# A change to a kernel

A Trainium2 kernel in Tile. Each change is traced through the code before it is run; then its result is given, and at the end why.

## The inputs

From the reference program:

~~~python
D_MODEL = 2048
BATCH = 1
SEQ = 256
DEPTH = 2
N_A_LAYERS = DEPTH // 2
N_B_LAYERS = DEPTH - N_A_LAYERS
PLE_DIM = 256
FFN_DIM = -(-8 * D_MODEL // (3 * 256)) * 256
GMLP_CHUNK = 128
GMLP_WIDTH = D_MODEL
GMLP_GROUP_DIM = 128
GMLP_GROUPS = GMLP_WIDTH // GMLP_GROUP_DIM
HEAD_DIM = 128
N_HEADS = D_MODEL // HEAD_DIM
N_KV_GROUPS = 2
HEADS_PER_GROUP = N_HEADS // N_KV_GROUPS
N_BRANCH = 3
CMP_BLOCK = 32
CMP_STRIDE = 16
CMP_HIDDEN = 256
SLC_BLOCK = 64
N_SELECT = 16
WINDOW = 512
Q_BLOCK = 128
N_BUCKETS = 32
MAX_DISTANCE = 128
EPS = 1e-6
NEG_INF = -1e30
kernel_name = 'hybrid_gmlp_nsa_yoco_trunk'
~~~

The reference program's inputs, by name, type and shape:

~~~text
x: float32 [1, 256, 2048]
p: float32 [2, 1, 256, 256]
norm_mix: float32 [2, 2048]
norm_ffn: float32 [2, 2048]
norm_ple: float32 [2, 2048]
a_w_in: float32 [1, 2048, 4096]
a_norm_v: float32 [1, 2048]
a_w_s: float32 [1, 16, 128, 128]
a_b_s: float32 [1, 16, 128]
a_w_out: float32 [1, 2048, 2048]
kv_norm: float32 [2048]
kv_w: float32 [2048, 1536]
k_norm: float32 [3, 128]
cmp_pe_k: float32 [32, 128]
cmp_pe_v: float32 [32, 128]
cmp_wk1: float32 [4096, 256]
cmp_wk2: float32 [256, 128]
cmp_wv1: float32 [4096, 256]
cmp_wv2: float32 [256, 128]
b_w_in: float32 [1, 2048, 2096]
b_q_norm: float32 [1, 128]
b_w_out: float32 [1, 2048, 2048]
rel_bias: float32 [32, 16]
ffn_w_in: float32 [2, 2048, 11264]
ffn_w_out: float32 [2, 5632, 2048]
ple_w: float32 [2, 256, 2048]
ple_gate: float32 [2, 2048, 2048]
~~~

## The kernel

This version passes the check below. Parts that the changes do not touch are left out, as marked.

~~~python
import math
from contextlib import ExitStack
import concourse.bass as bass
import concourse.tile as tile
from concourse import mybir
from concourse.masks import make_identity
from concourse._compat import with_exitstack
F32 = mybir.dt.float32
F32R = mybir.dt.float32r
AF = mybir.ActivationFunctionType
ALU = mybir.AluOpType
AX = mybir.AxisListType
D = 2048
SEQ = 256
TT = 2
P = 128
KD = D // P
FFN = 5632
KF = FFN // P
NC = 512
NCH = D // NC
FCH = FFN // NC
H = 16
HD = 128
G = 2
NB = 32
PLE = 256
EPS = 1e-6
NEG = -1e30
KT = 2
RW = 528
BC = 32
SCALE = HD ** -0.5
Q_CHUNKS = [(0, 3, 432, 48), (3, 4, 512, 0), (7, 3, 384, 0), (10, 3, 384, 0), (13, 3, 384, 0)]
PLAN = {
    "v1": " |  |  | x0 | x1 | sq0 sq1 | sq2 sq3 rs | v0",
    "ple": "e0 x0 | e1 x1 | pj | ",
    "kvc": "e2 | e3 | x2 | x3 |  |  |  | ",
    "kv0": "cT0 |  | kb0 | kb1 | cT1 kb2 | kb3 | kb4 | kb5",
    "kv1": "kb6 | kT0 kb7 | vb0 | kh vb1 | kk vb2 | vb3 | | vb4",
    "q0": "kt vb5 | kT1 | vb6 | vb7 |  | vh | vv | ",
    "q3": " |  |  | qT0 | s0 | s1 | t0 | s2",
    "q7": "t1 |  | v1 qT3 | t2 s3 |  | s4 | t3 | s5",
    "q10": "v3 t4 | s6 | t5 | qT7 | s7 | v5 t6 | s8 | t7",
    "q13": " | s9 | v7 t8 | qT10 | t9 s10 |  | s11 | v9 t10",
    "bo": "s12 | t11 |  | v11 t12 | qT13 | s13 | s14 | t13 | s15 | v13 t14 | t15 | v15",
}
PK_GAIN = 0
PK_KN = 7 * KD
PK_QN = PK_KN + 3
PK_PE = PK_QN + 1
PK_BS = PK_PE + 64
PK_ANY = PK_BS + 16
PK_W = PK_ANY + 1
G_MIX0, G_FFN0, G_PLE0, G_KV, G_MIX1, G_FFN1, G_PLE1 = range(7)
NPAIR = KD // 2
class Pairs:
    def __init__(self, seven, later):
        self.seven, self.later = seven, later
        self.num = [3 if j in seven else 5 if j in later else 2 for j in range(NPAIR)]
        self.off = [sum(self.num[:j]) for j in range(NPAIR)]
        assert sum(self.num) <= EX_N
    def of_unit(self, c):
        return self.seven + tuple(j for j in self.later if c >= self.later[j])
EX_N = 28
FFN_PAIRS = Pairs((2, 4, 6), {0: 2, 1: 3, 5: 1})
PLE_PAIRS = Pairs((), {3: 0, 5: 0, 7: 0})
@with_exitstack
def trunk_kernel(ctx: ExitStack, tc: tile.TileContext, a: dict, out: bass.AP):
    nc = tc.nc
    const = ctx.enter_context(tc.tile_pool(name="const", bufs=1))
    act_p = ctx.enter_context(tc.tile_pool(name="actp", bufs=1))
    tp = ctx.enter_context(tc.tile_pool(name="tp", bufs=2))
    sm = ctx.enter_context(tc.tile_pool(name="sm", bufs=2))
    ps_acc = ctx.enter_context(tc.tile_pool(name="ps_acc", bufs=4, space=bass.MemoryType.PSUM))
    gen = {}
    def open_gen(wide):
        if gen:
            gen["stack"].close()
        gen["stack"] = ctx.enter_context(ExitStack())
        gen["pool"] = gen["stack"].enter_context(
            tc.tile_pool(name="ps_two" if wide else "ps_gen", bufs=2 if wide else 4, space=bass.MemoryType.PSUM))
    open_gen(False)
    dram = ctx.enter_context(tc.tile_pool(name="dram", bufs=1, space=bass.MemoryType.DRAM))
    ident = const.tile([P, P], F32, name="ident")
    make_identity(nc, ident)
    pk = const.tile([P, PK_W + 8], F32, name="pk")
    for c0, c1 in ((0, KD), (KD, PK_W)):
        nc.scalar.dma_start(pk[:, c0:c1], a["pk"][:, c0:c1])
    neg_half = const.tile([P, 16], F32, name="neg_half")
    nc.vector.memset(neg_half, -0.5)
    xp = ctx.enter_context(tc.tile_pool(name="xp", bufs=1, reuse_waits="tile"))
    cur = {}
    def new_x():
        cur["x"] = xp.tile([P, TT, D], F32, tag="x", name="x_sb")
    new_x()
    nc.scalar.activation(neg_half[:, 8:], neg_half[:, :8], AF.Copy)
    def gain(which, k):
        c = PK_GAIN + which * KD + k
        return pk[:, c:c + 1]
    def f32v(t):
        return t.bitcast(F32)
    def split(hi, lo, src, scale=None):
        if scale is None:
            nc.scalar.activation(hi, src, AF.Copy)
            nc.vector.tensor_tensor(lo, src, f32v(hi), ALU.subtract)
        else:
            nc.scalar.activation(hi, src, AF.Copy, scale=scale)
            nc.vector.scalar_tensor_tensor(lo, src, scale, f32v(hi), op0=ALU.mult, op1=ALU.subtract)
    def mm3(ps, lh, ll, rh, rl, start, stop):
        nc.tensor.matmul(ps, lh, rh, start=start, stop=False)
        nc.tensor.matmul(ps, lh, rl, start=False, stop=False)
        nc.tensor.matmul(ps, ll, rh, start=False, stop=stop)
    def open_stream(wide):
        cur["sb"] = es = ExitStack()
        cur["kt"] = 2 * KT if wide else KT
        cur["nblk"] = cur["nw"] = 0
        cur["four"] = cur["want_four"] = False
        for nm in ("raw", "wh", "wl"):
            cur[nm] = es.enter_context(tc.tile_pool(name="w_" + nm, bufs=2 if wide else 4, reuse_waits="tile"))
        cur["third"] = es.enter_context(tc.tile_pool(name="w_third", bufs=1, reuse_waits="tile")) if wide else None
        return es
    def wtile(nm, dt, i):
        pool = cur["third"] if cur["third"] is not None and i % 3 == 0 else cur[nm]
        return pool.tile([P, cur["kt"] * NC], dt, tag=nm, name=nm)
    def acc_bank(nm):
        return ps_acc.tile([P, NC], F32, tag="acc", name=nm)
    def gen_bank(nm):
        return gen["pool"].tile([P, NC], F32, tag="gen", name=nm)
    def two_banks(nm):
        return gen["pool"].tile([P, 2 * NC], F32, tag="two", name=nm)
    def rsqrt_mean(dst, ss, n):
        w = ss.shape[-1]
        ms = sm.tile([P, 16], F32, tag="ms", name="ms")
        pr = ss.shape[0]
        nc.vector.tensor_scalar(ms[:pr, :w], ss, 1.0 / n, EPS, op0=ALU.mult, op1=ALU.add)
        nc.gpsimd.tensor_tensor(dst, ms[:pr, :w], neg_half[:pr, :w], ALU.pow)
    last_load = [None]
    def wraw(src, off, kt, n, parts=1):
        i = cur["nblk"]
        cur["nblk"] += 1
        raw = wtile("raw", F32, i)
        sz = P * kt * n
        if parts > 1:
            for i in range(parts):
                f = slice(i * kt * n // parts, (i + 1) * kt * n // parts)
                last_load[0] = nc.sync.dma_start(raw[:, f], src[off:off + sz].rearrange("(p f) -> p f", p=P)[:, f])
            return raw
        last_load[0] = nc.sync.dma_start(
            raw[:, :kt * n].rearrange("p (b f) -> p b f", f=KT * n),
            src[off:off + sz].rearrange("(b p f) -> p b f", p=P, f=KT * n))
        return raw
    def wpair():
        n = 4 if cur["four"] else 3
        if cur["nw"] % n == 0:
            cur["four"], cur["nw"] = cur["want_four"], 0
        i = cur["nw"]
        cur["nw"] += 1
        if cur["four"]:
            if i % 4 == 0:
                w4 = xp.tile([P, 2, D], F32R, tag="x", name="w4")
                return w4[:, 0, :], w4[:, 1, :]
            i = i % 4 - 1
        return wtile("wh", F32R, i), wtile("wl", F32R, i)
    def wblock(src, off, n, kt=KT, parts=1, gains=None):
        raw = wraw(src, off, kt, n, parts)
        wh, wl = wpair()
        if gains is not None:
            for j in range(kt):
                f = slice(j * n, (j + 1) * n)
                split(wh[:, f], wl[:, f], raw[:, f], gain(gains[0], gains[1] + j))
            return wh, wl
        for i in range(parts):
            f = slice(i * kt * n // parts, (i + 1) * kt * n // parts)
            split(wh[:, f], wl[:, f], raw[:, f])
        return wh, wl
    def gemm_acc(nm):
        return [acc_bank(f"{nm}_{t}") for t in range(TT)]
    def gemm_blocks(accs, acth, actl, src, off, n, nk, parts=1, which=None, extra=None):
        def block(kb, kt):
            pieces = parts if kb == 0 else 1
            wh, wl = wblock(src, off + kb * P * n, n, kt, pieces, None if which is None else (which, kb))
            order = [(t, j) for t in range(TT) for j in range(kt)]
            for t, j in order if pieces == 1 else sorted(order, key=lambda tj: tj[1]):
                cs = slice(t * P, (t + 1) * P)
                k = kb + j
                if extra and (k, t) in extra[2]:
                    form = [ex[:, extra[2][k, t], :] for ex in extra[:2]]
                else:
                    form = acth[:, k, cs], actl[:, k, cs]
                mm3(accs[t][:, :n], form[0], form[1],
                    wh[:, j * n:(j + 1) * n], wl[:, j * n:(j + 1) * n],
                    start=(k == 0), stop=(k == nk - 1))
        return [lambda kb=kb: block(kb, min(cur["kt"], nk - kb)) for kb in range(0, nk, cur["kt"])]
    todo = {}
    def weave(blocks, plan=None):
        plan = plan.split("|") if plan else [""] * len(blocks)
        assert len(plan) == len(blocks)
        for blk, names in zip(blocks, plan):
            blk()
            for nm in names.split():
                todo.pop(nm)()
    def gemm(nm, acth, actl, src, off, n, nk, plan=None, which=None):
        accs = gemm_acc(nm)
        weave(gemm_blocks(accs, acth, actl, src, off, n, nk, which=which), plan)
        return accs
    def big_pair(tag, nm):
        hi = act_p.tile([P, KD, SEQ], F32R, tag=tag + "h", name=nm + "h")
        lo = act_p.tile([P, KD, SEQ], F32R, tag=tag + "l", name=nm + "l")
        return hi, lo
    def x_chunk_stats(ss, c):
        for t in range(TT):
            junk = tp.tile([P, NC], F32, tag="t1", name="junk")
            nc.scalar.activation(junk, cur["x"][:, t, c * NC:(c + 1) * NC], AF.Square,
                                 accum_out=ss[:, t, c:c + 1])
# ... lines 216 to 228 left out
    def new_forms(pool, nm, tag):
        return big_pair(tag, nm) + (pool.tile([P, EX_N, P], F32R, tag="exh", name="exh", align_bytes=512),
                                    pool.tile([P, EX_N, P], F32R, tag="exl", name="exl", align_bytes=512))
    def x_chunk_forms(dst, which, c, pairs=FFN_PAIRS):
        hi, lo, exh, exl = dst
        for j in (2 * c, 2 * c + 1):
# ... lines 235 to 240 left out
            f = tp.tile([P, 8, P], F32, tag="t2", name="f")
# ... lines 242 to 247 left out
            else:
# ... lines 249 to 254 left out
                a0, a1, b0, b1 = (f[:, i, :] for i in range(4))
                s2, s4 = (f[:, 2 + ne + i, :] for i in range(2))
                nc.vector.scalar_tensor_tensor(a1, a1, -1.0, b1, op0=ALU.mult, op1=ALU.subtract)
                nc.vector.scalar_tensor_tensor(s2, a1, -1.0, a0, op0=ALU.mult, op1=ALU.subtract)
                nc.vector.tensor_tensor(s4, b0, s2, ALU.subtract)
            split(hi[:, k:k + 2, :].rearrange("p k s -> p (k s)"), lo[:, k:k + 2, :].rearrange("p k s -> p (k s)"),
                  f[:, 0:4, :].rearrange("p f s -> p (f s)"))
            split(exh[:, e:e + ne, :], exl[:, e:e + ne, :], f[:, 4:4 + ne, :])
    def new_ss():
        return sm.tile([P, TT, NCH], F32, tag="ss", name="ss")
    def finish_rstd(ss):
        tot = sm.tile([P, TT], F32, tag="tot", name="tot")
        nc.vector.tensor_reduce(tot, ss, axis=AX.X, op=ALU.add)
        r = sm.tile([P, TT], F32, tag="rstd", name="rstd")
        rsqrt_mean(r, tot, D)
        return r
    def add_to_x(accs, c):
        for t in range(TT):
            xs = cur["x"][:, t, c * NC:(c + 1) * NC]
            nc.vector.tensor_tensor(xs, accs[t], xs, ALU.add)
    def mid_T(dst, k0, src):
        hi, lo = dst
        for kk in range(0, 4, 2):
            pt = gen_bank("mT")
            for j in range(2):
                for t in range(TT):
                    nc.tensor.transpose(pt[:, j * SEQ + t * P:j * SEQ + (t + 1) * P],
                                        src[:, t, (kk + j) * P:(kk + j + 1) * P], ident)
            dsth = hi[:, k0 + kk:k0 + kk + 2, :].rearrange("p k s -> p (k s)")
            dstl = lo[:, k0 + kk:k0 + kk + 2, :].rearrange("p k s -> p (k s)")
            split(dsth, dstl, pt)
    xd = dram.tile([P, TT, D], F32, name="xd")
    def spill_x(c):
        cs = slice(c * NC, (c + 1) * NC)
        nc.gpsimd.dma_start(xd[:, :, cs], cur["x"][:, :, cs])
    CH_D = D * NC
    open_stream(False)
    hT = big_pair("h", "hA")
    def load_xT(kk, parts=1):
        xt = tp.tile([P, KT * SEQ], F32, tag="t0", name="xt")
        for i in range(parts):
            f = slice(i * KT * SEQ // parts, (i + 1) * KT * SEQ // parts)
            nc.sync.dma_start(xt[:, f], a["xT"][:, kk * SEQ:(kk + KT) * SEQ][:, f])
        for j in range(KT):
            split(hT[0][:, kk + j, :], hT[1][:, kk + j, :], xt[:, j * SEQ:(j + 1) * SEQ],
                  gain(G_MIX0, kk + j))
    def load_x(t):
        with tc.issue_after(last_load[0].ins):
            nc.sync.dma_start(cur["x"][:, t, :], a["x"][t * P:(t + 1) * P, :])
    bias_rep = dram.tile([BC, H, RW], F32, name="bias_rep")
    def load_bias():
        both = tp.tile([33, RW + H], F32, tag="t1", name="tbl")
        oh, tbl = both[:, :RW], both[:, RW:]
        nc.vector.memset(tbl, 1.0)
        with tc.issue_after(last_load[0].ins):
            nc.sync.dma_start(tbl[:NB, :], a["rel"])
            nc.sync.dma_start(oh, a["onehot"])
        return tbl, oh
    def prepare_bias(tbl, oh):
        rt = tp.tile([H, RW], F32, tag="t0", name="rt")
        for hs in (slice(0, RW // 2), slice(RW // 2, RW)):
            pr = gen_bank("pr")
            nc.tensor.matmul(pr[:H, :RW // 2], tbl, oh[:, hs], start=True, stop=True)
            nc.vector.tensor_copy(rt[:, hs], pr[:H, :RW // 2])
        d0 = dram.tile([H, RW], F32, name="d0")
        nc.sync.dma_start(d0, rt)
        d0v = d0[:, :]
        nc.sync.dma_start(bias_rep, bass.AP(tensor=d0v.tensor, offset=d0v.offset,
                                            ap=[[0, BC], [RW, H], [1, RW]]))
    with ExitStack() as actx:
        ap_ = actx.enter_context(tc.tile_pool(name="ap", bufs=1))
        v_sb = ap_.tile([P, TT, D], F32, name="v_sb")
        gv = ap_.tile([P, D], F32, name="gv")
# ... lines 328 to 330 left out
        def v_out(c, accs):
            for t in range(TT):
                vs = v_sb[:, t, c * NC:(c + 1) * NC]
                nc.scalar.activation(vs, accs[t], AF.Gelu_apprx_tanh, scale=rs[0][:, t:t + 1])
                junk = tp.tile([P, NC], F32, tag="t1", name="junk")
                nc.scalar.activation(junk, vs, AF.Square, accum_out=ssv[:, t, c:c + 1])
# ... lines 337 to 339 left out
        for b, blk in enumerate(blks):
            blk()
            if b + 1 < len(blks):
                load_xT((b + 1) * KT)
        todo["x0"], todo["x1"] = lambda: load_x(0), lambda: load_x(1)
        for cc in range(NCH):
            todo[f"sq{cc}"] = lambda cc=cc: x_chunk_stats(ss, cc)
        todo["rs"] = lambda: rs.append(finish_rstd(ss))
        todo["v0"] = lambda: v_out(0, accs0)
        accs = gemm("v1", hT[0], hT[1], a["a_w_in"], (NCH + 1) * CH_D, NC, KD, PLAN["v1"])
        v_out(1, accs)
        with tc.issue_after(last_load[0].ins):
# ... lines 352 to 359 left out
        for c in range(NCH):
            accs = gemm(f"u{c}", hT[0], hT[1], a["a_w_in"], c * CH_D, NC, KD)
            u = tp.tile([P, TT, NC], F32, tag="t0", name="u")
            for t in range(TT):
                nc.scalar.activation(u[:, t, :], accs[t], AF.Gelu_apprx_tanh, scale=rs[:, t:t + 1])
            ws = ap_.tile([P, 4, P], F32, tag="ws", name="ws", bufs=2)
# ... lines 366 to 369 left out
            wsh = ap_.tile([P, 4, P], F32R, tag="wsh", name="wsh", bufs=2)
            wsl = ap_.tile([P, 4, P], F32R, tag="wsl", name="wsl", bufs=2)
            split(wsh, wsl, ws)
            vh = tp.tile([P, TT, NC], F32R, tag="t1", name="vh")
            vl = tp.tile([P, TT, NC], F32R, tag="t2", name="vl")
            for t in range(TT):
                vs = v_sb[:, t, c * NC:(c + 1) * NC]
                nc.vector.scalar_tensor_tensor(vs, vs, rv[:, t:t + 1], gv[:, c * NC:(c + 1) * NC],
                                               op0=ALU.mult, op1=ALU.mult)
                split(vh[:, t, :], vl[:, t, :], vs)
            for gg in range(0, 4, 2):
# ... lines 381 to 386 left out
                for j in range(2):
# ... lines 388 to 390 left out
                    nc.vector.scalar_tensor_tensor(
                        u[:, :, gs], svo, pk[:, PK_BS + c * 4 + g:PK_BS + c * 4 + g + 1], u[:, :, gs],
                        op0=ALU.add, op1=ALU.mult)
            mid_T(gT, c * 4, u)
    xctx = ExitStack()
    exp = xctx.enter_context(tc.tile_pool(name="exp", bufs=1, side="right", reuse_waits="tile"))
# ... lines 397 to 399 left out
        accs = gemm(f"ao{c}", gT[0], gT[1], a["a_w_out"], c * CH_D, NC, KD)
# ... lines 401 to 411 left out
    def block_unit(c, forms, win, pairs, early=()):
# ... lines 413 to 418 left out
        def prod(b, j, form, wh, wl, s, stop):
            if b not in bank:
                bank[b] = (gen_bank if b in (1, 6, 7) else acc_bank)(f"p{b}")
            ws = slice(s * NC, (s + 1) * NC)
            mm3(bank[b], form[0], form[1], wh[:, ws], wl[:, ws], b not in done, stop)
            done.add(b)
        def plain(k, t):
            return hi[:, k, t * P:(t + 1) * P], lo[:, k, t * P:(t + 1) * P]
        def extra(e):
            return exh[:, e, :], exl[:, e, :]
        for at_, j in enumerate(order):
# ... lines 430 to 436 left out
            if j in pairs7:
                s3, s2, s4 = (extra(e + i) for i in ((0, 2, 3) if j in pairs.later else (0, 1, 2)))
                t13 = tp.tile([P, 2, NC], F32, tag="t2", name="t13")
                nc.vector.tensor_tensor(t13, r[:, 1:3], r[:, 0:1].to_broadcast([P, 2, NC]), ALU.subtract)
                t24 = tp.tile([P, 2, NC], F32, tag="t2", name="t24")
                nc.vector.tensor_tensor(t24[:, 0], r[:, 2], t13[:, 0], ALU.add)
                nc.vector.tensor_tensor(t24[:, 1], r[:, 3], t24[:, 0], ALU.subtract)
                split(wh[:, NC:], wl[:, NC:], raw[:, NC:])
                prod(1, j, plain(ka, 0), wh, wl, 1, j == last[1])
                prod(2, j, plain(kb, 0), wh, wl, 3, j == last[2])
                prod(3, j, s4, wh, wl, 2, j == last[3])
                wh, wl = wpair()
                for i, t in enumerate((t13, t24)):
                    split(wh[:, 2 * i * NC:2 * (i + 1) * NC], wl[:, 2 * i * NC:2 * (i + 1) * NC],
                          t.rearrange("p s n -> p (s n)"))
                prod(6, j, s2, wh, wl, 2, j == last[6])
                prod(7, j, s3, wh, wl, 1, j == last[7])
                prod(4, j, plain(kb, 1), wh, wl, 3, j == last[4])
                prod(5, j, plain(ka, 1), wh, wl, 0, j == last[5])
# ... lines 456 to 467 left out
    def add(o, p, i):
        nc.vector.tensor_tensor(o, p, i, ALU.add)
    def ffn_unit(c, forms, win, rstd, early=()):
        bank = block_unit(c, forms, win, FFN_PAIRS, early)
        rs = rstd[0]
        A = tp.tile([P, TT, NC], F32, tag="t0", name="gt")
        B = tp.tile([P, TT, NC], F32, tag="t1", name="up")
# ... lines 475 to 480 left out
        nc.scalar.activation(A[:, 1], A[:, 1], AF.Silu, scale=rs[:, 1:2])
        nc.vector.tensor_tensor(B, bank[5].unsqueeze(1).to_broadcast([P, TT, NC]), B, ALU.add)
        nc.vector.scalar_tensor_tensor(B[:, 1], B[:, 1], rs[:, 1:2], A[:, 1], op0=ALU.mult, op1=ALU.mult)
        add(B[:, 0], bank[3], B[:, 0])
        nc.vector.scalar_tensor_tensor(B[:, 0], B[:, 0], rs[:, 0:1], A[:, 0], op0=ALU.mult, op1=ALU.mult)
        return B
    def ffn(layer, hT, ss, which, which_next):
# ... lines 488 to 497 left out
        def out_job(p, c, nT):
# ... lines 499 to 503 left out
            if nT is None:
                part = tp.tile([P, TT, NC], F32, tag="t0", name="part")
# ... lines 506 to 534 left out
    def ple(layer, hT, ss, done):
        rs = finish_rstd(ss)
        pt = tp.tile([P, 2, SEQ], F32, tag="t1", name="pt")
        with tc.issue_after(last_load[0].ins):
            nc.sync.dma_start(pt, a["pT"][layer])
        pth = tp.tile([P, 2, SEQ], F32R, tag="t1", name="pth")
        ptl = tp.tile([P, 2, SEQ], F32R, tag="t0", name="ptl")
# ... lines 542 to 544 left out
        def embed(c):
            pj = [gen_bank("pj") for _ in range(TT)]
            for blk in gemm_blocks(pj, pth, ptl, a["ple_w"][layer], c * PLE * NC, NC, 2):
                blk()
            return pj
        def sigmoid(sg, t, src):
            nc.scalar.activation(sg[:, t], src, AF.Sigmoid, scale=rs[:, t:t + 1])
        def add_embedded(c, t, pj, sg):
            for hs in (slice(0, NC // 2), slice(NC // 2, NC)):
                nc.vector.tensor_tensor(sg[:, t, hs], pj[t][:, hs], sg[:, t, hs], ALU.mult)
                xs = cur["x"][:, t, c * NC + hs.start:c * NC + hs.stop]
                nc.vector.tensor_tensor(xs, sg[:, t, hs], xs, ALU.add)
        def unit(u, early=()):
            bank = block_unit(u, hT, gate, pairs, early)
            pj = embed(2 * u), embed(2 * u + 1)
            A = tp.tile([P, TT, NC], F32, tag="t0", name="sgA")
            B = tp.tile([P, TT, NC], F32, tag="t1", name="sgB")
# ... lines 562 to 567 left out
            sigmoid(A, 1, A[:, 1])
            nc.vector.tensor_tensor(B, bank[5].unsqueeze(1).to_broadcast([P, TT, NC]), B, ALU.add)
            sigmoid(B, 1, B[:, 1])
            add(B[:, 0], bank[3], B[:, 0])
            sigmoid(B, 0, B[:, 0])
            def out(i):
                for t in range(TT):
                    add_embedded(2 * u + i, t, pj[i], (B, A)[i])
            return [lambda: out(0), lambda: done(2 * u), lambda: out(1), lambda: done(2 * u + 1)]
        steps = unit(0)
        if layer == 0:
            todo["e2"], todo["x2"], todo["e3"], todo["x3"] = unit(1, steps)
            return
        todo["e0"], todo["x0"], todo["e1"], todo["x1"] = steps
        rows = {(2 * j, 1): pairs.off[j] + 4 for j in pairs.later}
        for c in range(2, NCH):
            accs = gemm_acc(f"pg{c}")
            blks = gemm_blocks(accs, hT[0], hT[1], gate, c * CH_D, NC, KD, extra=(hT[2], hT[3], rows))
            pjs = []
            todo["pj"] = lambda: pjs.extend(embed(c))
            weave(blks, PLAN["ple"] if c == 2 else "pj |  |  | ")
            sg = tp.tile([P, TT, NC], F32, tag="t0", name="sg")
            for t in range(TT):
# ... lines 591 to 597 left out
    def after_ple0(c):
        x_chunk_T(hT2, None, c)
        x_chunk_stats(ss2, c)
# ... lines 601 to 605 left out
    with ExitStack() as bctx:
        bp = bctx.enter_context(tc.tile_pool(name="bp", bufs=1))
        places = {"cmp": bctx.enter_context(ExitStack())}
        cmp_p = places["cmp"].enter_context(tc.tile_pool(name="cmpp", bufs=1))
        def att():
            if "at" not in places:
                places["cmp"].close()
                places["at"] = bctx.enter_context(tc.tile_pool(name="at", bufs=2))
            return places["at"]
        KTW = 2 * SEQ + 16
        KTh = bp.tile([P, G, KTW], F32R, name="KTh")
        KTl = bp.tile([P, G, KTW], F32R, name="KTl")
        Vh = bp.tile([P, 2, TT, G, HD], F32R, name="Vh")
        Vl = bp.tile([P, 2, TT, G, HD], F32R, name="Vl")
        VC = bp.tile([P, G, HD], F32R, name="VC")
        brv = bias_rep[:, :, :]
        sel = bp.tile([60, 30], F32, name="sel")
        nc.vector.tensor_tensor(sel, ident[:60, :30], ident[:60, 30:60], ALU.add)
        zeros = bp.tile([P, 68], F32, name="zeros")
        nc.vector.memset(zeros, 0.0)
        w2 = bp.tile([P, 2, 2, HD], F32, name="w2")
        nc.gpsimd.dma_start(w2, a["cmp_w2"])
        def compress_steps(kv):
            st = {}
            def part(b):
# ... lines 631 to 642 left out
                if b == 7:
                    st["hid"] = tp.tile([60, NC], F32, tag="t2", name="hid")
                    nc.vector.tensor_copy(st["hid"], ph[:60, :])
            def hidden():
# ... lines 647 to 651 left out
                if kv == 1:
                    rep = st["rep"] = tp.tile([P, 2, G, P], F32, tag="t2", name="rep")
                    nc.vector.memset(rep, 0.0)
                    for j in range(2):
                        nc.scalar.activation(rep[:, j].rearrange("p g (i m) -> p g i m", i=4)[:, :, :3, :15],
                                             pt[:, j * 32:j * 32 + 30].rearrange("p (g m) -> p g m", g=G).unsqueeze(2)
                                             .to_broadcast([P, G, 3, 15]), AF.Gelu_apprx_tanh)
                    return
                st["hidT"] = sm.tile([P, 2, 32], F32, tag="hidT", name="hidT_sb")
                nc.scalar.activation(st["hidT"][:, :, :30], pt[:, :64].rearrange("p (j m) -> p j m", j=2)[:, :, :30],
                                     AF.Gelu_apprx_tanh)
            def keys():
                po = gen_bank("cmpo")
                for j in range(2):
                    nc.tensor.matmul(po[:30, :HD], st["hidT"][:, j, :30], w2[:, 0, j, :], start=(j == 0), stop=(j == 1))
                kc = st["kc"] = tp.tile([30, HD], F32, tag="t2", name="kc")
                nc.vector.tensor_copy(kc, po[:30, :HD])
                junk = tp.tile([30, HD], F32, tag="t2", name="junk")
                ssc = sm.tile([30, 1], F32, tag="ssc", name="ssc")
                nc.scalar.activation(junk, kc, AF.Square, accum_out=ssc)
                rc = sm.tile([30, 1], F32, tag="rc", name="rc")
                rsqrt_mean(rc, ssc, HD)
                nc.vector.tensor_scalar(kc, kc, rc, None, op0=ALU.mult)
            def keys_T():
                pk2 = gen_bank("kcT")
                nc.tensor.transpose(pk2[:, :30], st["kc"], ident[:30, :30])
                kct = sm.tile([P, G, 16], F32, tag="kct", name="kct")
                nc.vector.memset(kct, 0.0)
                nc.vector.tensor_scalar(kct[:, :, :15], pk2[:, :30].rearrange("p (g j) -> p g j", g=G),
                                        pk[:, PK_KN:PK_KN + 1], None, op0=ALU.mult)
                split(KTh[:, :, :16], KTl[:, :, :16], kct)
            def values():
                po = gen_bank("cmpo")
                for g in range(G):
                    for j in range(2):
                        nc.tensor.matmul(po[:, g * HD:(g + 1) * HD], st["rep"][:, j, g, :],
                                         w2[:, 1, j, :], start=(j == 0), stop=(j == 1))
                pov = po[:, :G * HD].rearrange("p (g d) -> p g d", g=G)
                nc.scalar.activation(VC, pov, AF.Copy)
                nc.vector.tensor_tensor(VC[32:64], pov[32:64], f32v(VC[32:64]), ALU.subtract)
            return ([lambda b=b: part(b) for b in range(8)],
                    [hidden, keys, keys_T] if kv == 0 else [hidden, values])
        def kv_proc(br, accs):
            kr = tp.tile([P, TT, G, HD], F32, tag="t0", name="kr")
# ... lines 696 to 700 left out
            sq = tp.tile([P, TT * G, HD], F32, tag="t2", name="sqk")
            krf = kr.rearrange("p t g d -> p (t g) d")
            nc.scalar.activation(sq, krf, AF.Square)
            ssk = sm.tile([P, 12], F32, tag="ssk", name="ssk")[:, :4]
            nc.vector.tensor_reduce(ssk, sq, axis=AX.X, op=ALU.add)
            rk = sm.tile([P, 4], F32, tag="rk", name="rk")
            rsqrt_mean(rk, ssk, HD)
            nc.vector.tensor_tensor(krf, krf, rk.unsqueeze(2).to_broadcast([P, 4, HD]), ALU.mult)
            def k_T():
                pt = gen_bank("ksT")
                for g in range(G):
                    for t in range(TT):
                        nc.tensor.transpose(pt[:, g * SEQ + t * P:g * SEQ + (t + 1) * P], kr[:, t, g, :], ident)
                for t in range(TT):
                    bs = slice(16 + t * 256 + br * P, 16 + t * 256 + (br + 1) * P)
                    split(KTh[:, :, bs], KTl[:, :, bs], pt.rearrange("p (g t s) -> p g t s", g=G, t=TT)[:, :, t],
                          pk[:, PK_KN + 1 + br:PK_KN + 2 + br])
            return k_T
        cmpT = [None, None]
        def cmp_proc(accs):
            kvc = tp.tile([P, TT, NC], F32, tag="t0", name="kvc")
            for t in range(TT):
                nc.scalar.activation(kvc[:, t, :], accs[t], AF.Copy, scale=rs[:, t:t + 1])
            def c_T(kv):
                pt = gen_bank("kvT")
                for g in range(G):
                    for t in range(TT):
                        nc.tensor.transpose(pt[:, g * SEQ + t * P:g * SEQ + (t + 1) * P],
                                            kvc[:, t, kv * 256 + g * HD:kv * 256 + (g + 1) * HD], ident)
                Tf = tp.tile([P, 32, 30], F32, tag="t2", name="Tf")
                for half in range(2):
                    pe = pk[:, PK_PE + kv * 32 + half * 16:PK_PE + kv * 32 + half * 16 + 16]
                    for g in range(G):
                        src = pt[:, g * SEQ:(g + 1) * SEQ].rearrange("p (j l) -> p l j", l=16)
                        nc.vector.tensor_tensor(Tf[:, half * 16:(half + 1) * 16, g * 15:(g + 1) * 15],
                                                src[:, :, half:half + 15],
                                                pe.unsqueeze(2).to_broadcast([P, 16, 15]), ALU.add)
                T = cmpT[kv] = cmp_p.tile([P, 32 * 60 + 68], F32R, tag=f"T{kv}", name="T", align_bytes=512)
                Tv = T[:, :32 * 60].rearrange("p (l m) -> p l m", m=60)
                split(Tv[:, :, :30], Tv[:, :, 30:], Tf)
                nc.vector.tensor_copy(T[:, 32 * 60:], zeros)
            return [lambda: c_T(0), lambda: c_T(1)]
        accs = gemm("kvc", hT2[0], hT2[1], a["kv_w"], 0, NC, KD, PLAN["kvc"], G_KV)
        rs = finish_rstd(ss2)
        todo["cT0"], todo["cT1"] = cmp_proc(accs)
        for kv, names in ((0, ("kh", "kk", "kt")), (1, ("vh", "vv"))):
            parts, steps = compress_steps(kv)
            for b in range(8):
                todo[f"{'kv'[kv]}b{b}"] = parts[b]
            todo.update(zip(names, steps))
        accs = gemm("kv0", hT2[0], hT2[1], a["kv_w"], CH_D, NC, KD, PLAN["kv0"], G_KV)
        todo["kT0"] = kv_proc(0, accs)
        accs = gemm("kv1", hT2[0], hT2[1], a["kv_w"], 2 * CH_D, NC, KD, PLAN["kv1"], G_KV)
        todo["kT1"] = kv_proc(1, accs)
        gates = bp.tile([P, H, 6], F32, name="gates")
        oT = []
        pair = {}
        def attn_steps(h, qh, ql, e):
            g = h // (H // G)
            st = {}
            def scores():
                S = two_banks("s")
                q1h, q1l = qh[:, e, P:], ql[:, e, P:]
                q0h, q0l = qh[:, e, :P], ql[:, e, :P]
                mm3(S[:, 224:512], q1h, q1l, KTh[:, g, :288], KTl[:, g, :288], True, True)
                mm3(S[:, 512:752], q1h, q1l, KTh[:, g, 288:], KTl[:, g, 288:], True, True)
                mm3(S[:, 752:], q0h, q0l, KTh[:, g, :272], KTl[:, g, :272], True, True)
                bias = att().tile([P, 416], F32, tag="bias", name="bias", align_bytes=128, bufs=3)
                for p0 in range(0, P, BC):
                    nc.sync.dma_start(bias[p0:p0 + BC, :400],
                                      bass.AP(tensor=brv.tensor, offset=brv.offset + 127 - p0 + h * RW,
                                              ap=[[H * RW - 1, BC], [1, 400]]))
                L = att().tile([P, 896], F32, tag="L", name="L", align_bytes=128)
                L1 = L[:, :512].rearrange("p (k b s) -> p k b s", k=2, b=2)
                LC = L[:, 864:896].rearrange("p (b s) -> p b s", b=2)
                L0 = L[:, 608:864].rearrange("p (b s) -> p b s", b=2)
                s1v = S[:, 240:752].rearrange("p (k b s) -> p k b s", k=2, b=2)
                s0v = S[:, 768:].rearrange("p (b s) -> p b s", b=2)
                b1 = bias[:, :SEQ].rearrange("p (k s) -> p k s", k=2)
                b0 = bias[:, P:SEQ]
                rows = [(4, LC[:, 0], S[:, 224:240], bias[:, 16:272].rearrange("p (i r) -> p i r", r=16)[:, :, 15]),
                        (0, L1[:, :, 0], s1v[:, :, 0], b1), (1, L1[:, :, 1], s1v[:, :, 1], b1),
                        (5, LC[:, 1], S[:, 752:768], bias[:, 144:400].rearrange("p (i r) -> p i r", r=16)[:, :, 15]),
                        (2, L0[:, 0], s0v[:, 0], b0), (3, L0[:, 1], s0v[:, 1], b0)]
                nmx = att().tile([P, 6], F32, tag="nmx", name="nmx")
                sums = att().tile([P, 6], F32, tag="sums", name="sums")
                for r, lv, sv_, bv in rows:
                    nc.vector.tensor_tensor_reduce(out=lv, in0=sv_, in1=bv, scale=-1.0, scalar=3e38,
                                                   op0=ALU.add, op1=ALU.min, accum_out=nmx[:, r:r + 1])
                    nc.scalar.activation(lv, lv, AF.Exp, bias=nmx[:, r:r + 1], scale=-1.0,
                                         accum_out=sums[:, r:r + 1])
                rr = att().tile([P, 6], F32, tag="rr", name="rr")
                nc.vector.reciprocal(rr, sums)
                nc.vector.tensor_tensor(rr, rr, gates[:, h, :], ALU.mult)
                lc = L[:, 864:896]
                nc.vector.tensor_tensor(LC, LC, rr[:, 4:6].unsqueeze(2).to_broadcast([P, 2, 16]), ALU.mult)
                nc.scalar.activation(L[:, 512:576].bitcast(F32R).rearrange("p (i m) -> p i m", i=2),
                                     lc.unsqueeze(1).to_broadcast([P, 2, 32]), AF.Copy)
                nc.vector.tensor_tensor(L1, L1, rr[:, 0:2].unsqueeze(1).unsqueeze(3).to_broadcast([P, 2, 2, P]),
                                        ALU.mult)
                nc.vector.tensor_tensor(L0, L0, rr[:, 2:4].unsqueeze(2).to_broadcast([P, 2, P]), ALU.mult)
                nc.vector.tensor_tensor(L[:, 576:608], lc, L[:, 512:544], ALU.subtract)
                st["L"] = L
            def transposes():
                L = st["L"]
                pab = two_banks("pab")
                pa, pb = pab[:, :NC], pab[:, NC:]
                for b in range(2):
                    nc.tensor.transpose(pa[:, b * SEQ:b * SEQ + P], L[:, 608 + b * P:608 + (b + 1) * P], ident)
                    nc.tensor.transpose(pa[:, b * SEQ + P:(b + 1) * SEQ], L[:, b * P:(b + 1) * P], ident)
                    nc.tensor.transpose(pb[:, b * P:(b + 1) * P], L[:, 256 + b * P:256 + (b + 1) * P], ident)
                    nc.tensor.transpose(pb[:, 384 - b * P:512 - b * P], L[:, 512 + b * 16:640 + b * 16], ident)
                par = h % 2
                if par == 0:
                    pair["bh"] = att().tile([P, 2, 4, P], F32R, tag="pbh", name="pbh", align_bytes=128, bufs=1)
                    pair["bl"] = att().tile([P, 2, 2, P], F32R, tag="pbl", name="pbl", align_bytes=128, bufs=1)
                    for nm in ("pah", "pal"):
                        pair[nm] = att().tile([P, 2, 2, SEQ], F32R, tag=nm, name=nm, align_bytes=128, bufs=1)
                split(*(pair[nm][:, par].rearrange("p b s -> p (b s)") for nm in ("pah", "pal")), pa)
                bh = pair["bh"][:, par].rearrange("p j s -> p (j s)")
                nc.scalar.activation(bh, pb, AF.Copy)
                nc.vector.tensor_tensor(pair["bl"][:, par].rearrange("p j s -> p (j s)"), pb[:, :SEQ],
                                        f32v(bh[:, :SEQ]), ALU.subtract)
            def values():
                if not oT:
                    oT.extend(big_pair("h", "oT"))
                pv = two_banks("pv")[:, :NC]
                po = pv.rearrange("p (e s) -> p e s", e=2)
                bh, bl, ah, al = (pair[nm] for nm in ("bh", "bl", "pah", "pal"))
                bc = bh[:, :, 2:4].rearrange("p e j s -> p e (j s)")
                passes = [(po, V[:, b, 0, g, :], ah[:, :, b, :]) for b in range(2) for V in (Vh, Vl)]
                passes += [(po, Vh[:, b, 0, g, :], al[:, :, b, :]) for b in range(2)]
                passes += [(po[:, :, P:], V[:, b, 1, g, :], bh[:, :, b]) for b in range(2) for V in (Vh, Vl)]
                passes += [(po, VC[:, g, :], bc)]
                passes += [(po[:, :, P:], Vh[:, b, 1, g, :], bl[:, :, b]) for b in range(2)]
                for i, (o, w, r) in enumerate(passes):
                    nc.tensor.matmul(o, w, r, start=i == 0, stop=i == len(passes) - 1)
                split(oT[0][:, h - 1:h + 1, :].rearrange("p k s -> p (k s)"),
                      oT[1][:, h - 1:h + 1, :].rearrange("p k s -> p (k s)"), pv)
            return scores, transposes, values
        def q_proc(accs, h0, nh, n, c0):
            q = tp.tile([P, TT, 4, HD], F32, tag="t0", name="q")
            for t in range(TT):
                nc.scalar.activation(q[:, t, :nh, :], accs[t][:, c0:n].rearrange("p (h d) -> p h d", d=HD),
                                     AF.Copy, scale=rs[:, t:t + 1])
            if c0:
                for t in range(TT):
                    gp = accs[t][:, :48].rearrange("p (h b) -> p h b", b=3)
                    o = 2 - 2 * t
                    nc.scalar.activation(gates[:, :, o:o + 2], gp[:, :, 1:3], AF.Sigmoid, scale=rs[:, t:t + 1])
                    nc.scalar.activation(gates[:, :, 5 - t:6 - t], gp[:, :, 0:1], AF.Sigmoid, scale=rs[:, t:t + 1])
                nc.vector.tensor_scalar(gates[:, :, 5], gates[:, :, 5], pk[:, PK_ANY:PK_ANY + 1], None, op0=ALU.mult)
            sq = tp.tile([P, TT, 4, HD], F32, tag="t0", name="sqq")
            nc.scalar.activation(sq[:, :, :nh, :], q[:, :, :nh, :], AF.Square)
            ssq = sm.tile([P, TT, 4], F32, tag="ssq", name="ssq")
            nc.vector.memset(ssq, 1.0)
            nc.vector.tensor_reduce(ssq[:, :, :nh], sq[:, :, :nh, :], axis=AX.X, op=ALU.add)
            rq = sm.tile([P, TT, 4], F32, tag="rq", name="rq")
            rsqrt_mean(rq.rearrange("p t h -> p (t h)"), ssq.rearrange("p t h -> p (t h)"), HD)
            for t in range(TT):
                nc.vector.scalar_tensor_tensor(q[:, t, :nh, :], q[:, t, :nh, :], SCALE,
                                               rq[:, t, :nh].unsqueeze(2).to_broadcast([P, nh, HD]),
                                               op0=ALU.mult, op1=ALU.mult)
            qh = tp.tile([P, 4, SEQ], F32R, tag="t1", name="qh")
            ql = tp.tile([P, 4, SEQ], F32R, tag="t2", name="ql")
            def q_T():
                pts = two_banks("qT")
                for e in range(nh):
                    for t in range(TT):
                        nc.tensor.transpose(pts[:, e * SEQ + t * P:e * SEQ + (t + 1) * P], q[:, t, e, :], ident)
                for e0 in range(0, nh, 2):
                    ne = min(2, nh - e0)
                    split(qh[:, e0:e0 + ne, :].rearrange("p e s -> p (e s)"),
                          ql[:, e0:e0 + ne, :].rearrange("p e s -> p (e s)"), pts[:, e0 * SEQ:(e0 + ne) * SEQ],
                          pk[:, PK_QN:PK_QN + 1])
            return q_T, [attn_steps(h0 + e, qh, ql, e) for e in range(nh)]
        off = 0
        for h0, nh, n, c0 in Q_CHUNKS:
            if h0 == 3:
                open_gen(True)
            accs = gemm(f"q{h0}", hT2[0], hT2[1], a["b_w_in"], off, n, KD, PLAN[f"q{h0}"], G_MIX1)
            off += D * n
            todo[f"qT{h0}"], heads = q_proc(accs, h0, nh, n, c0)
            for e, (scores, transposes, values) in enumerate(heads):
                todo.update({f"s{h0 + e}": scores, f"t{h0 + e}": transposes})
                if (h0 + e) % 2:
                    todo[f"v{h0 + e}"] = values
        acc2 = [gemm_acc(f"bo{c}") for c in range(2)]
        blk2 = [gemm_blocks(acc2[c], oT[0], oT[1], a["b_w_out"], c * CH_D, NC, KD) for c in range(2)]
        weave(blk2[0][:6] + blk2[1][:6], PLAN["bo"])
        open_gen(False)
    assert not todo
    xctx = ExitStack()
    exp = xctx.enter_context(tc.tile_pool(name="exp", bufs=1, side="right", reuse_waits="tile"))
    hT = new_forms(exp, "hF1", "big")
    ss = new_ss()
    for c in range(NCH):
        if c < 2:
            accs = acc2[c]
            blks = blk2[c][6:]
        else:
            accs = gemm_acc(f"bo{c}")
            blks = gemm_blocks(accs, oT[0], oT[1], a["b_w_out"], c * CH_D, NC, KD)
        weave(blks)
        add_to_x(accs, c)
        spill_x(c)
        if c < NCH - 1:
            x_chunk_forms(hT, G_FFN1, c)
            x_chunk_stats(ss, c)
    cur["sb"].close()
    fctx = open_stream(True)
    hT, ss = ffn(1, hT, ss, G_FFN1, G_PLE1)
    def store(c):
        for t in range(TT):
            nc.scalar.dma_start(out[t * P:(t + 1) * P, c * NC:(c + 1) * NC], cur["x"][:, t, c * NC:(c + 1) * NC])
    ple(1, hT, ss, store)
    fctx.close()
    xctx.close()
def _tiled(w, widths=None):
    import numpy as np
    K, N = w.shape
    widths = widths or [NC] * (N // NC)
    flat = np.empty(K * N, dtype=w.dtype)
    o = c0 = 0
    for n in widths:
        blk = flat[o:o + K * n].reshape(K // (P * KT), P, KT, n)
        blk[...] = w[:, c0:c0 + n].reshape(K // (P * KT), KT, P, n).transpose(0, 2, 1, 3)
        o += K * n
        c0 += n
    return flat
def _paired(w):
    import numpy as np
    K, N = w.shape
    w = w.reshape(K // (2 * P), 2, P, 2, N // 2 // NC, NC)[:, :, :, ::-1]
    return np.ascontiguousarray(w.transpose(4, 0, 1, 2, 3, 5)).reshape(-1)
def _paired_chunks(w):
    import numpy as np
    K, N = w.shape
    w = w.reshape(K // (2 * P), 2, P, N // (2 * NC), 2, NC)
    return np.ascontiguousarray(w.transpose(3, 0, 1, 2, 4, 5)).reshape(-1)
def _buckets(dist):
    import numpy as np
    n = np.maximum(dist, 0)
    me = NB // 2
    nf = np.maximum(n, 1).astype(np.float32)
    large = me + (np.log(nf / np.float32(me)) / np.float32(math.log(128 / me)) * np.float32(NB - me)).astype(np.int32)
    return np.where(n < me, n, np.minimum(large, NB - 1))
def _onehot():
    import numpy as np
    dist = 255 - np.arange(RW)
    cols = np.arange(RW)
    ok = dist >= 0
    oh = np.zeros((NB + 1, RW), np.float32)
    oh[_buckets(dist)[ok], cols[ok]] = 1.0
    oh[NB, cols[~ok]] = NEG
    return oh
def _layout(i):
    import numpy as np
    A = {k: np.asarray(v) for k, v in i.items()}
    r = {}
    x = A["x"].reshape(SEQ, D)
    r["x"] = np.ascontiguousarray(x)
    r["xT"] = np.ascontiguousarray(x.T.reshape(KD, P, SEQ).transpose(1, 0, 2)).reshape(P, KD * SEQ)
    p = A["p"].reshape(2, SEQ, PLE)
    r["pT"] = np.ascontiguousarray(p.transpose(0, 2, 1).reshape(2, 2, P, SEQ).transpose(0, 2, 1, 3))
    pk = np.zeros((P, PK_W), np.float32)
    gains = [A["norm_mix"][0], A["norm_ffn"][0], A["norm_ple"][0], A["kv_norm"],
             A["norm_mix"][1], A["norm_ffn"][1], A["norm_ple"][1]]
    for j, g in enumerate(gains):
        pk[:, PK_GAIN + j * KD:PK_GAIN + (j + 1) * KD] = g.reshape(KD, P).T
    pk[:, PK_KN:PK_KN + 3] = A["k_norm"].T
    pk[:, PK_QN] = A["b_q_norm"][0]
    pk[:, PK_PE:PK_PE + 32] = A["cmp_pe_k"].T
    pk[:, PK_PE + 32:PK_PE + 64] = A["cmp_pe_v"].T
    pk[:, PK_BS:PK_BS + 16] = A["a_b_s"][0].T
    pk[31:, PK_ANY] = 1.0
    r["pk"] = pk
    r["gv"] = A["a_norm_v"].reshape(D)
    r["wsT"] = np.ascontiguousarray(A["a_w_s"][0].transpose(2, 0, 1))
    r["rel"] = A["rel_bias"]
    r["onehot"] = _onehot()
    r["a_w_in"] = _tiled(A["a_w_in"][0])
    r["a_w_out"] = _tiled(A["a_w_out"][0])
    r["kv_w"] = _tiled(A["kv_w"])
    r["cmp_w1"] = np.stack([A[n].reshape(8, 4, P, 256).transpose(0, 2, 1, 3)
                            for n in ("cmp_wk1", "cmp_wv1")]).reshape(-1)
    r["cmp_w2"] = np.ascontiguousarray(
        np.stack([A[n].reshape(2, P, HD) for n in ("cmp_wk2", "cmp_wv2")]).transpose(2, 0, 1, 3))
    w = A["b_w_in"][0]
    wq = np.concatenate([w[:, D:], w[:, :D]], axis=1)
    r["b_w_in"] = _tiled(wq, [c[2] for c in Q_CHUNKS])
    r["b_w_out"] = _tiled(A["b_w_out"][0])
    r["ffn_w_in"] = np.stack([_paired(A["ffn_w_in"][l]) for l in range(2)])
    w = A["ple_gate"]
    r["ple_gate"] = np.stack([_paired_chunks(w[0]),
                              np.concatenate([_paired_chunks(w[1][:, :2 * NC]), _tiled(w[1][:, 2 * NC:])])])
    for n in ("ffn_w_out", "ple_w"):
        r[n] = np.stack([_tiled(A[n][l]) for l in range(2)])
    return r
def kernel(**inputs):
    import numpy as np
    from concourse import bacc
    from concourse.bass_utils import run_bass_kernel_spmd
    arrays = {f"in_{k}": np.ascontiguousarray(v) for k, v in _layout(inputs).items()}
    nc = bacc.Bacc("TRN2", target_bir_lowering=False, num_devices=1)
    aps = {k[3:]: nc.dram_tensor(k, v.shape, mybir.dt.from_np(v.dtype), kind="ExternalInput").ap()
           for k, v in arrays.items()}
    out = nc.dram_tensor("out", (SEQ, D), F32, kind="ExternalOutput").ap()
    with tile.TileContext(nc) as tc:
        trunk_kernel(tc, aps, out)
    res = run_bass_kernel_spmd(nc, [arrays], core_ids=[0])
    return res.results[0]["out"].reshape(1, SEQ, D)
~~~

## The check

Each version is built for the chip and then run in the instruction-level simulator with its race detector on. The run must end, and the outputs must be finite and agree with the reference within bounds. A version can fail by a data race, a semaphore race, a deadlock, NaN or inf, wrong values, a read of memory that it has not written, or a refusal by the build. The simulator fills memory that was never written with NaN and refuses most reads of bytes that still belong to an earlier tile. Tile gives a tile its slot at its first write; tiles of one tag take their slots in the order in which the code first writes them, while other ready work may be reordered; a deadlock over slots is found when the kernel is built. The race detector takes semaphore waits and drains, with what follows from them, as order. Queue order serves between TensorE's matmuls and transposes, except in the row-tile case below; on another engine it does not order a compute instruction's write after an earlier compute instruction's read, whatever the distance. It also counts as data races, when nothing orders them, two engines on one PSUM bank and 32-partition quadrant, reads included; two matmuls from different row tiles of one tiling mode into one bank and quadrant; and two Pool instructions in which different Q7 cores both read or both write the same 16 partitions, the cores being counted from each operand's start partition. A wait on an engine's compute instruction covers its earlier compute instructions. Most reads of SBUF or PSUM bytes last written under another tensor's name are refused, padding included.

## Change 1, to the kernel above

~~~diff
--- before.py
+++ after.py
@@ -39,11 +39,11 @@
     "kv0": "cT0 |  | kb0 | kb1 | cT1 kb2 | kb3 | kb4 | kb5",
     "kv1": "kb6 | kT0 kb7 | vb0 | kh vb1 | kk vb2 | vb3 | | vb4",
     "q0": "kt vb5 | kT1 | vb6 | vb7 |  | vh | vv | ",
-    "q3": " |  |  | qT0 | s0 | s1 | t0 | s2",
-    "q7": "t1 |  | v1 qT3 | t2 s3 |  | s4 | t3 | s5",
-    "q10": "v3 t4 | s6 | t5 | qT7 | s7 | v5 t6 | s8 | t7",
-    "q13": " | s9 | v7 t8 | qT10 | t9 s10 |  | s11 | v9 t10",
-    "bo": "s12 | t11 |  | v11 t12 | qT13 | s13 | s14 | t13 | s15 | v13 t14 | t15 | v15",
+    "q3": " |  | n0 | qT0 | s0 | s1 | t0 | s2",
+    "q7": "t1 | n3 | v1 qT3 | t2 s3 |  | s4 | t3 | s5",
+    "q10": "v3 | t4 | s6 | n7 t5 | qT7 | v5 | s7 | t6",
+    "q13": "s8 | t7 | s9 | n10 v7 | qT10 | t8 | s10 | t9",
+    "bo": "s11 | v9 | t10 | n13 s12 t11 | qT13 | v11 t12 | s13 | s14 | t13 s15 | v13 t14 | t15 | v15",
 }
 PK_GAIN = 0
 PK_KN = 7 * KD
@@ -857,10 +857,11 @@
             nc.vector.tensor_reduce(ssq[:, :, :nh], sq[:, :, :nh, :], axis=AX.X, op=ALU.add)
             rq = sm.tile([P, TT, 4], F32, tag="rq", name="rq")
             rsqrt_mean(rq.rearrange("p t h -> p (t h)"), ssq.rearrange("p t h -> p (t h)"), HD)
-            for t in range(TT):
-                nc.vector.scalar_tensor_tensor(q[:, t, :nh, :], q[:, t, :nh, :], SCALE,
-                                               rq[:, t, :nh].unsqueeze(2).to_broadcast([P, nh, HD]),
-                                               op0=ALU.mult, op1=ALU.mult)
+            def q_norm():
+                for t in range(TT):
+                    nc.vector.scalar_tensor_tensor(q[:, t, :nh, :], q[:, t, :nh, :], SCALE,
+                                                   rq[:, t, :nh].unsqueeze(2).to_broadcast([P, nh, HD]),
+                                                   op0=ALU.mult, op1=ALU.mult)
             qh = tp.tile([P, 4, SEQ], F32R, tag="t1", name="qh")
             ql = tp.tile([P, 4, SEQ], F32R, tag="t2", name="ql")
             def q_T():
@@ -873,14 +874,14 @@
                     split(qh[:, e0:e0 + ne, :].rearrange("p e s -> p (e s)"),
                           ql[:, e0:e0 + ne, :].rearrange("p e s -> p (e s)"), pts[:, e0 * SEQ:(e0 + ne) * SEQ],
                           pk[:, PK_QN:PK_QN + 1])
-            return q_T, [attn_steps(h0 + e, qh, ql, e) for e in range(nh)]
+            return q_norm, q_T, [attn_steps(h0 + e, qh, ql, e) for e in range(nh)]
         off = 0
         for h0, nh, n, c0 in Q_CHUNKS:
             if h0 == 3:
                 open_gen(True)
             accs = gemm(f"q{h0}", hT2[0], hT2[1], a["b_w_in"], off, n, KD, PLAN[f"q{h0}"], G_MIX1)
             off += D * n
-            todo[f"qT{h0}"], heads = q_proc(accs, h0, nh, n, c0)
+            todo[f"n{h0}"], todo[f"qT{h0}"], heads = q_proc(accs, h0, nh, n, c0)
             for e, (scores, transposes, values) in enumerate(heads):
                 todo.update({f"s{h0 + e}": scores, f"t{h0 + e}": transposes})
                 if (h0 + e) % 2:
~~~

### Trace

1. The hunks, in order.
 - `PLAN["q3"]` to `PLAN["bo"]`: new steps `n0`, `n3`, `n7`, `n10`, `n13`; several `s`, `t` and `v` steps move later. Touched are, among others, tags `L`, `bias`, `pah`, `pal`, `pbh`, `pbl`, the `two` PSUM banks and the tile `oT` of tag `h`.
 - `q_proc`: the two `scalar_tensor_tensor` calls on `q` move into a closure `q_norm`. Touched are `q` (tag `t0`) and `rq` (pool `sm`).
 - `return q_norm, q_T, [...]`: three values in place of two.
 - The caller unpacks into `todo[f"n{h0}"]`, `todo[f"qT{h0}"]`, `heads`.

2. Slot counts. `weave` asserts `len(plan) == len(blocks)`. The new q3, q7, q10 and q13 plans split into 8 entries each. `gemm_blocks` with `nk` = 16 and `cur["kt"]` = 2 gives 8 blocks; the unchanged q0 plan, also 8 entries, confirms that `kt` is 2 here. The bo plan has s11, v9, t10, (n13 s12 t11), qT13, (v11 t12), s13, s14, (t13 s15), (v13 t14), t15, v15: 12 entries against 6 + 6 blocks. The assertion holds.

3. Is every name registered before its pop, and popped exactly once? s: 0,1,2 in q3; 3,4,5 in q7; 6,7 in q10; 8,9,10 in q13; 11 to 15 in bo. t: 0; 1,2,3; 4,5,6; 7,8,9; 10 to 15. v: 1; 3,5; 7; 9,11,13,15. Heads 3 to 6 are registered before the q7 weave, 7 to 9 before q10, 10 to 12 before q13, 13 to 15 before bo. s6 in q10 and s8 in q13 both come after registration. All n and qT names appear once. `assert not todo` holds on these names.

4. `q_norm` against its readers. `q_T` transposes `q[:, t, e, :]`, so n must come before qT. Pairs: n0 slot 2 / qT0 slot 3; n3 slot 1 / qT3 slot 2; n7 slot 3 / qT7 slot 4; n10 slot 3 / qT10 slot 4; n13 slot 3 / qT13 slot 4. In each case the normalisation precedes the transposes, and Tile tracks the read after write on `q`. The operands are the old ones: SBUF fp32 on VectorE.

5. Do the longer lives of `q` and `rq` break their slots? Tag `t0` has 2 slots: q(0), sqq(0), q(3), sqq(3) and so on. The last reader of q(0) is qT0 in the q3 weave, traced before `q_proc` of chunk 3. The same holds for qT3 before q(7), qT7 before q(10), and qT10 before q(13). `rq` has 2 slots, and n(h0) runs before the next chunk's `rq` is written. No cycle.

6. `qh`/`ql`, 2 slots in `t1`/`t2`, first written in q_T. qh(7) at qT7 needs qh(0) free: s2 is in q3. qh(10) at qT10 needs qh(3) free: s6 is in q10 slot 2, earlier. qh(13) at qT13 needs qh(7) free: s9 is in q13 slot 2, earlier. s11 and s12 read qh(10), which no later qh replaces. This closes on `ql = tp.tile([P, 4, SEQ], F32R, tag="t2", name="ql")` with `bufs=2`.

7. `L`, 2 slots: it is enough that s(h+2) follows t(h). The new order is s0 s1 t0 s2 | t1 t2 s3 s4 t3 s5 | t4 s6 t5 s7 t6 | s8 t7 s9 t8 s10 t9 | s11 t10 s12 t11 t12 s13 s14 t13 s15 t14 t15. Checking: s3 after t1, s5 after t3, s7 after t5, s8 after t6, s9 after t7, s11 after t9, s12 after t10, s14 after t12, s15 after t13. All hold, so no slot deadlock arises here.

8. The `pair` tiles have `bufs=1`, and `values` looks up `pair` when called. v(2k+1) must stand after t(2k+1) and before t(2k+2). v1 follows t1 and precedes t2; v3 opens q10 before t4; v5 is in slot 5 before t6 in slot 7; v7 is in q13 slot 3 before t8 in slot 5; v9 is in bo slot 1 before t10; v11 stands before t12 in one entry; v13 before t14; v15 last. All hold.

9. PSUM. `two_banks` tiles are drained within the step that writes them: S by the reduces, pab by the split and copies, pv and pts by splits. They take the 2 slots in trace order of their first writes. The four `acc` banks of bo are needed while q13's are read by the activations in `q_proc`, traced earlier. Nothing new is found.

10. Does every out-projection block find its part of `oT` written? `gemm_blocks(acc2[c], oT[0], oT[1], ...)` reads `acth[:, k, cs]` for k = kb, kb+1. Block i of `blk2[0][:6]` reads k = 2i and 2i+1. The writer is `split(oT[0][:, h - 1:h + 1, :]...)` in v(2i+1). In `weave`, `blk()` runs first and then the names of that slot, so v(2i+1) must be in a slot below i.
 - Block 0 (k 0,1): v1, in q7. Good.
 - Block 1 (k 2,3): v3, in q10. Good.
 - Block 2 (k 4,5): v5, in q10. Good.
 - Block 3 (k 6,7): v7, in q13. Good.
 - Block 4 (k 8,9): v9, bo slot 1. Good.
 - Block 5 (k 10,11): v11 stands in bo slot 5, and `blk()` of slot 5 is traced before it.
 The old plan had v11 in slot 3, before block 5.

11. Could anything else have written `oT[:, 10:12, :]`? `oT.extend(big_pair("h", "oT"))` makes one pair at v1. Its only printed writers are the splits of `values`, each covering two heads; v1 to v9 cover k 0 to 9. Block 5 issues `mm3(accs[t]..., form[0], form[1], ...)` with k = 10 and 11 from `oT[0]` and `oT[1]`. For those bytes Tile has no earlier write under that tile, so no dependency delays the matmuls until v11; v11's later split becomes a write after that read. The slot of tag `h` earlier held `hA`, so the bytes are another tile's leftovers.

12. Could reordering save it? Dependencies follow trace order; once the read is traced first, the later write waits for it. The fault therefore holds on every schedule. The second half, slots 6 to 11, reads k 0 to 11 for c = 1; its block 5 is slot 11, after v11, and is sound. `blk2[c][6:]` reads k 12 to 15 after the weave, when v13 and v15 are done.

13. Weighing. Normalisation, slots, L rotation, pair lifetime and plan lengths all close. The certain fault is block 5 of the first output chunk multiplying heads 10 and 11 of `oT` before `values` of head 11 writes them. The simulator refuses such a matmul's read of bytes last written under another tensor's name, so this refusal should come before any comparison of values. The forecast is a failure by reading bytes that `oT` has not written.

Verdict before the run: it reads memory that it has not written, or goes out of bounds (chance of passing: 3 in 100).

### Result

The version read memory that it had not written, or went out of bounds.

~~~text
RuntimeError: Attempt to read data for sbuf tensor oTh_9640 (id: 1397) accessed memory that's potentially conflicting with
  - hP0h_7025 (line 208, id: 1000)
~~~

## Trying a fix

Steps 10 and 11 found this fault: the refused read of `oTh_9640` is `oT[0]` in block 5 of the first output chunk. The conflicting `hP0h_7025`, line 208, is the earlier tile whose bytes remain there, not `hA`. Only `v11` needs an earlier slot, after `t11`.

~~~diff
--- before.py
+++ after.py
@@ -44,5 +44,5 @@
     "q10": "v3 | t4 | s6 | n7 t5 | qT7 | v5 | s7 | t6",
     "q13": "s8 | t7 | s9 | n10 v7 | qT10 | t8 | s10 | t9",
-    "bo": "s11 | v9 | t10 | n13 s12 t11 | qT13 | v11 t12 | s13 | s14 | t13 s15 | v13 t14 | t15 | v15",
+    "bo": "s11 | v9 | t10 | n13 s12 t11 | v11 qT13 | t12 | s13 | s14 | t13 s15 | v13 t14 | t15 | v15",
 }
 PK_GAIN = 0
~~~

With `v11` in slot 4, heads 10 and 11 of `oT` are written before block 5 is traced. The plan keeps 12 entries; `v11` still follows `t11` and precedes `t12`, so the `pair` tiles hold. The `two` banks are only taken in another order, and `n13` still precedes `qT13`. The remaining risk is a fault elsewhere in the new plans that the stopped run never reached; a recount of their names and slots finds none. Chance of passing: 93 in 100.

The patched version passed the check.

The pass confirms in the simulator that the rest of the changed plan and the `q_norm` closure hold, as the try's recount expected. `v11` moves one slot, so heads 10 and 11 are written before block 5 reads them. That cures the fault; every `n` step and the other moved steps stay where the change put them. The pass settles nothing about the chip, and nothing was timed.

## Why change 1 failed

Tile draws dependencies from traced order, so a write traced after a read waits for that read. The deciding rule, a refused read of bytes left under another name, is the check's and shows in the message; the order comes from the code. Before the change, `v11` in slot 3 protected block 5. By the code, a chip would multiply leftovers of `hP0h` into two heads' terms and give wrong values (not run).

The trace in hindsight. The forecast was right. Step 10 decided it by tabulating, for each block, the slot of the `values` step that fills its k pair; steps 11 and 12 showed that no other printed writer and no reordering helps. Recounts of the 12 bo entries, the `L` rotation, the `pair` lifetimes and the norm-before-transpose slots agree with the code. Step 11 names `hA` as an earlier holder of tag `h`; the message names `hP0h`, allocated at line 208, the printed `hi = act_p.tile(...)` of `big_pair`. The call that gives the name `hP0` is not among the printed lines.

To carry over. When a schedule string that interleaves producers with matmul blocks is changed, list for each block the k range it reads and check that the step writing that range sits in an earlier slot, since here `blk()` runs before its own slot's names.
